# A change to a kernel

A Trainium2 kernel in raw Bass. Each change is traced through the code before it is run; then its result is given, and at the end why.

## The inputs

From the reference program:

~~~python
D_MODEL = 1024
BATCH = 1
SEQ = 256
DEPTH = 2
GRID_W = 64
CTX_LEN = 256
EPS = 1e-6
F_FLOOR = 1e-20
N_MOD = 6
HG_WIDTH = 512
HG_HEADS = 4
HG_DIM = HG_WIDTH // HG_HEADS
CHUNK = 16
SC_WIDTH = 512
SC_HALF = SC_WIDTH // 2
CONV_W = 3
IN_COLS = 5 * HG_WIDTH + 3 * SC_WIDTH
SPLITS = tuple(HG_WIDTH * i for i in range(1, 6)) + (5 * HG_WIDTH + SC_WIDTH, 5 * HG_WIDTH + 2 * SC_WIDTH)
PEER_HEADS = 8
PEER_QDIM = 256
PEER_HALF = PEER_QDIM // 2
N_KEYS = 128
N_EXPERTS = N_KEYS * N_KEYS
PEER_TOPK = 16
PEER_BLOCK = 128
N_MIXERS = 3
N_LAYERS_A = (DEPTH + 2) // N_MIXERS
N_LAYERS_B = (DEPTH + 1) // N_MIXERS
N_LAYERS_C = DEPTH // N_MIXERS
HEAD_DIM = 64
N_HEADS = D_MODEL // (2 * HEAD_DIM)
V_HEAD_DIM = 2 * HEAD_DIM
Q_BLOCK = 128
ROPE_THETA = 10000.0
D_FF = 4 * D_MODEL
HYENA_EMB_DIM = 33
HYENA_FILTER_ORDER = 64
HYENA_SHORT_WIDTH = 3
HYENA_DECAY_TARGET = 1e-2
HYENA_FAST_DECAY_PCT = 0.3
HYENA_SLOW_DECAY_PCT = 1.5
CONV_WIDTH = 31
NORM_EPS = 1e-6
LN_EPS = 1e-5
def setup_inputs(seed=0):
    out = dict(first_inputs(seed))
    for name, value in second_inputs(seed + 1).items():
        if name != "x":
            out[name + "_2"] = value
    return out
def setup_inputs(seed=0):
    import zlib
    import numpy as np
    out = dict(_drawn_inputs(seed))
    spreads = {}
    factors = {'ctx': 15.378,
     'c_ctx': 6.63,
     'norm_mlp_post_2': 2.872,
     'attn_lambda_2': 8.0,
     'attn_subln_2': 21.499,
     'hy_b_in_2': 4.31,
     'hy_b_short_2': 5.367,
     'hy_filt_freq_2': 3.697,
     'hy_b_out_2': 64.0,
     'norm_mix_pre_2': 2.779,
     'norm_mix_post_2': 2.839}
    for name, (base, spread) in spreads.items():
        noise = np.random.default_rng([zlib.crc32(name.encode()), seed]).standard_normal(out[name].shape)
        drawn = base * np.exp(spread * noise) if base else spread * noise
        out[name] = jnp.asarray(drawn.astype(out[name].dtype))
    for name, factor in factors.items():
        out[name] = (out[name] * factor).astype(out[name].dtype)
    return out
~~~

## The kernel

This version passes the check below. Parts that the changes do not touch are left out, as marked.

~~~python
from contextlib import ExitStack
import itertools
import numpy as np
import concourse.bass as bass
from concourse import mybir
from concourse.alu_op_type import AluOpType as ALU
ACT = mybir.ActivationFunctionType
AX = mybir.AxisListType.X
F32 = mybir.dt.float32
F32R = mybir.dt.float32r
U32 = mybir.dt.uint32
U8 = mybir.dt.uint8
P = 128
T = 256
NT = T // P
D = 1024
KT = D // P
CW = 512
# ... lines 19 to 30 left out
FF = 4096
EMB, ORDER = 33, 64
SLOTS = 6
# ... lines 34 to 37 left out
        self.eng, self.sem, self.n = eng, sem, 0
    def do(self, ins):
        self.n += 1
        ins.then_inc(self.sem, 1)
    def settle(self):
        self.eng.wait_ge(self.sem, self.n)
class Linear:
    def __init__(self, src, n, g0, e0, gens, split, m0, count):
        self.src, self.n, self.g0, self.e0, self.gens = src, n, g0, e0, gens
        self.split, self.m0 = split, m0
        self.count = count
def program(nc, A, out):
# ... lines 50 to 56 left out
    def sem(name):
        return ctx.enter_context(nc.semaphore(name))
    with ctx:
        ring = sb("ring", [P, 2, KT, CW])
        xs = sb("xs", [P, NT, D])
        cs = sb("cs", [P, NT, D])
        hA, hB = sb("hA", [P, NT, D]), sb("hB", [P, NT, D])
        hT = sb("hT", [P, KT, T])
        vec = sb("vec", [P, 3, D])
        GAIN, SCALE, SHIFT = range(3)
        GATE = SCALE
        pgate = sb("pgate", [P, D])
# ... lines 69 to 78 left out
        stat = sb("stat", [P, 16])
        eps = sb("eps", [P, 1])
        ARENA = 27776
        arena = sb("arena", [P, ARENA])
        W_HI = 2 * (FF // P) * T + NT * D
        hT_hi, hT_lo = rounded("hT_hi", [P, KT, T], "hT"), rounded("hT_lo", [P, KT, T], "hB")
        w_lo = rounded("w_lo", [P, 2, KT, CW], "ring")
        w_hi = rounded("w_hi", [P, 2, KT, CW], "arena", W_HI)
        hid_hi = rounded("hid_hi", [P, FF // P, T], "arena")
        hid_lo = rounded("hid_lo", [P, FF // P, T], "arena", FF // P * T)
        ps = ctx.enter_context(nc.psum_tensor("ps", [P, 8, 512], F32))
        spectra = nc.dram_tensor("spectra", [2, T, D], F32, kind="Internal").ap()
# ... lines 91 to 106 left out
        QUARTERS = 4
# ... lines 108 to 110 left out
        tr_low = sem("tr_low")
        sq_done = sem("sq_done")
        hid_high = sem("hid_high")
        ring_done = sem("ring_done")
        bank_free = sem("bank_free")
# ... lines 116 to 121 left out
        vec_full = sem("vec_full")
        vec_used = sem("vec_used")
        normed = sem("normed")
# ... lines 125 to 138 left out
        resid = sem("resid")
# ... lines 140 to 163 left out
        tab_in = sem("tab_in")
# ... lines 165 to 178 left out
        hid = sem("hid")
# ... lines 180 to 183 left out
        f_sin = sem("f_sin")
        f_h = sem("f_h")
        f_taps = sem("f_taps")
        filt_in = sem("filt_in")
        spec_out = sem("spec_out")
        f_pm = sem("f_pm")
        k_mm = sem("k_mm")
        k_out = sem("k_out")
        vv_ready = sem("vv_ready")
        y_freq = sem("y_freq")
# ... lines 194 to 199 stand in the diff
        plan = []
        place = [0, 0]
        counts = {False: [0, 0], True: [0, 0]}
        def linear(src, n, gens=None, split=False):
            m0, count = sum(counts[True]), []
            for c in range(n):
                slot = (place[0] + c) % 2
                counts[split][slot] += 1
                count.append(counts[split][slot])
            L = Linear(src, n, place[0], place[1], gens or n, split, m0, count)
            place[0] += n
            place[1] += L.gens
            plan.append(L)
            return L
        def chunked(w, c0=0):
            v = w.rearrange("(k p) n -> p k n", p=P)
# ... lines 216 to 222 stand in the diff
            L_mod[l] = linear(chunked(A["w_mod4"][l]), 12)
        def plan_in(m, l, order, split=False):
            w = chunked(A["w_in"][l])
            L_in[m] = linear(lambda c: w(order[c]), len(order), split=split)
# ... lines 227 to 241 left out
        plan_in(3, 1, IN_ORDER), plan_in(2, 1, [1, 2, 0], True)
        plan_out(3, 1), plan_wq(2, 1)
# ... lines 244 to 257 stand in the diff
            return [(GAIN, g), (SHIFT, mod(l, who, j)), (SCALE, mod(l, who, j + 1))]
        X, C = 0, 1
        rows = {}
# ... lines 261 to 275 left out
        rows["m_0"] = [(GAIN, A["norm_mlp_post"][0]), (GATE, mod(2, X, 5))]
        rows["n_h"] = pre(3, X, A["norm_mix_pre"][1], 0)
        rows["o_1"] = [(GAIN, A["norm_mix_post"][1]), (GATE, mod(3, X, 2)), (SHIFT, A["hy_b_out"])]
# ... lines 279 to 286 stand in the diff
                continue
            total += 16 * len(rs)
            rows_in[name] = total
# ... lines 290 to 292 left out
        turn_no = {s: j for j, s in enumerate(
            ["n_c0", "p_c0", "n_x0", "p_x0", "n_x1", "n_c1", "p_x1", "n_kv", "kc", "n_q", "q", "kx", "ao",
             "n_m0", "n_h", "vv", "n_m1"])}
        parts_of = {"n_c0": L_in[0], "n_c1": L_in[2], "n_q": L_qkv,
# ... lines 297 to 303 stand in the diff
                (2, 0, 0, NSEL), (2, 1, 0, NSEL)]
# ... lines 305 to 307 left out
        SEG_END = list(itertools.accumulate(hi - lo for _, _, lo, hi in SEGS))
# ... lines 309 to 323 left out
        for k, at in zip(PICK_ORDER[1:5], (7, 11, 15, 19)):
            PICK_SLOTS[k] = [at, at + 1, at + 2, at + 2, at + 3]
        for k, at in zip(PICK_ORDER[5:13], (70, 87, 98, 109, 120, 131, 142, 153)):
            PICK_SLOTS[k] = [at + i for i in range(5)]
        for k, at in zip(PICK_ORDER[13:16], (160, 165, 170)):
            PICK_SLOTS[k] = [at + i for i in range(5)]
        for k, at in zip(PICK_ORDER[17:], (7, 20, 33, 46, 58, 68, 78)):
# ... lines 331 to 342 left out
        TIMES = {1: Times(12, 16, 21), 3: Times(PAIRS[3], PAIRS[3] + 3, PAIRS[3] + 5)}
# ... lines 344 to 380 left out
        a.at = MAIN
# ... lines 382 to 406 left out
        assert a.at <= W_HI
        a.at = W_HI
# ... lines 409 to 419 stand in the diff
        Kf = a.take(2, NT, D)
        dft = mod_io[:, :, :].rearrange("p a b -> p (a b)").rearrange("p (c t f) -> p c t f", c=2, t=NT)
        assert a.at >= 2 * (FF // P) * T
        idft = a.take(2, NT, T)
        assert a.at <= W_HI
        a.at = W_HI
        Vf = a.take(2, NT, D)
        vNat = a.take(NT, D)
        a.at = W_HI + 2 * KT * CW
        hyb = a.take(24)
        hysw = a.take(24, 3)
        hysb = a.take(24)
# ... lines 432 to 438 stand in the diff
        f_spec = arena[:, a.at:a.at + 4 * D].rearrange("p (c d) -> p c d", c=2)
# ... lines 440 to 458 left out
        N_ATT_TABS = len(att_tabs)
# ... lines 460 to 472 left out
        N_HY_TABS = len(hy_tabs)
# ... lines 474 to 486 left out
        def wall_at(eng, n):
            eng.drain().then_inc(wall, 1)
            eng.wait_ge(wall, 4 * (n + 1))
        @block.sync
        def _(sp):
# ... lines 492 to 508 left out
            def load_rows(name):
                if name in ALT_ROWS:
                    if name == "p_c0":
                        sp.wait_ge(ring_done, L_in[0].g0 + L_in[0].n + 2)
                    else:
                        sp.wait_ge(peer_out, 5)
# ... lines 515 to 520 stand in the diff
                    sp.dma_start(vec[:, row, :], src.partition_broadcast(P)).then_inc(vec_full, 16)
            def modulation(l):
                L = L_mod[l]
                with sp.Fori(0, L.n // 2) as i:
                    for u in range(2):
                        chunk(L, i * 2 + u, i, u)
                        sp.wait_ge(mod_stored[u], i * 16 + 16 * (6 * l + 1))
                        sp.dma_start(mod_io[0:2, u, :], A["b_mod4"][l, bass.ds(i * (2 * CW) + u * CW, CW)].partition_broadcast(2)
                                     ).then_inc(bias_in[u], 16)
            def modulated(l):
                for s in range(2):
                    sp.wait_ge(mod_stored[s], 16 * (6 * (l + 1) + 1))
# ... lines 533 to 584 left out
            load_rows("o_0")
            weights(L_ao)
# ... lines 587 to 594 stand in the diff
            load_rows("n_m1")
            weights(L_up[1])
            load_rows("m_1")
            weights(L_down[1])
        @block.tensor
        def _(pe):
            pe.sem_inc(ring_done, 2)
            def enter(L, u, i=0, e=None):
                g = L.g0 + u
                if L.split:
                    pe.wait_ge(low_done, i * (2 * QUARTERS) + QUARTERS * (L.m0 + u + 1))
                else:
                    pe.wait_ge(ring_full[g % 2], i * 16 + 16 * L.count[u])
                if e is not None:
                    pe.wait_ge(bank_free, i * 2 + (e + 1))
                return g % 2
# ... lines 611 to 623 left out
            def split_products(out_, stationary, moving, first, last):
                pe.matmul(out_, stationary[0], moving[0], start=first, stop=False)
                pe.matmul(out_, stationary[0], moving[1], start=False, stop=False)
                return pe.matmul(out_, stationary[1], moving[0], start=False, stop=last)
            def split_tokens_chunk(s, e, lhs, k0, first, last):
                for t in range(NT):
                    for k in range(KT):
                        ts = slice(t * P, (t + 1) * P)
                        mm = split_products(ps[:, 2 * (e % 2) + t, :], [x[:, k0 + k, ts] for x in lhs],
                                            [w[:, s, k, :] for w in (w_hi, w_lo)], first and k == 0, last and k == KT - 1)
                mm.then_inc(ring_done, 1)
# ... lines 635 to 641 left out
            def features(L, rhs, c0=0):
                if L.n - c0 >= 4 and (L.n - c0) % 2 == 0:
                    with pe.Fori(0, (L.n - c0) // 2) as i:
                        for u in range(2):
                            s = enter(L, c0 + u, i, L.e0 + c0 + u)
                            if L.split:
                                split_features_chunk(s, L.e0 + u)
                            else:
                                features_chunk(s, L.e0 + c0 + u, rhs)
                else:
                    for c in range(c0, L.n):
                        features_chunk(enter(L, c, 0, L.e0 + c), L.e0 + c, rhs)
            def tokens(L, lhs):
                if L.n >= 4:
                    with pe.Fori(0, L.n // 2) as i:
                        for u in range(2):
                            s = enter(L, u, i, L.e0 + u)
                            if L.split:
                                split_tokens_chunk(s, L.e0 + u, (hT_hi, hT_lo), 0, True, True)
                            else:
                                tokens_chunk(s, L.e0 + u, lhs)
                else:
                    for c in range(L.n):
                        tokens_chunk(enter(L, c, 0, L.e0 + c), L.e0 + c, lhs)
# ... lines 666 to 679 left out
            def turned(name):
                pe.wait_ge(tr_out, 4 * (turn_no[name] + 1))
                if name in parts_of:
                    pe.wait_ge(tr_low, 4 * (low_no[name] + 1))
            def turn_norm(name):
                turn(name, norm_buf[name], normed, lambda t: NT * norm_no[name] + t + 1)
                turned(name)
# ... lines 687 to 699 left out
            def turn_tile(name, src, t):
                r = turn_no[name]
                pe.wait_ge(normed, NT * norm_no[name] + t + 1)
                pe.wait_ge(tr_out, 4 * r)
                for half in range(2):
                    turn_quarter(src, r, 2 * t + half, 4 + 2 * t + half)
            def tile_turned(name, t):
                pe.wait_ge(tr_out, 4 * turn_no[name] + 2 * t + 2)
# ... lines 708 to 996 left out
            def scores(j):
# ... lines 998 to 1001 left out
                for half in range(2):
# ... lines 1003 to 1017 stand in the diff
                        pe.wait_ge(k_out, 2 * n + part)
# ... lines 1019 to 1120 left out
            turn("kx", kxN, heads_in, lambda t: NT + t + 1)
            pe.wait_ge(tr_out, 4 * (turn_no["kx"] + 1))
# ... lines 1123 to 1135 stand in the diff
                for half in range(2):
                    for j in range(4):
# ... lines 1138 to 1143 left out
            pe.wait_ge(tab_in, 16 * (N_ATT_TABS + N_HY_TABS))
            for b in range(KT):
                o = ps[:, 4 + b // 2, (b % 2) * T:(b % 2 + 1) * T]
                for part in range(2):
                    for ft in range(NT):
                        mm = pe.matmul(o, Yf[:, part, ft, b * P:(b + 1) * P], idft[:, part, ft, :],
# ... lines 1150 to 1159 stand in the diff
            roots = [0]
            def root(col):
                roots[0] += 1
                act.wait_ge(ms_ready, roots[0])
                act.activation(stat[:, col:col + NT], stat[:, col:col + NT], ACT.Sqrt, bias=eps[:, 0:1]).then_inc(root_ready, 1)
            def turn_norm(name):
                root(0)
                turn_parts(name)
            act.sem_inc(bank_free, 2)
            for s in range(2):
                act.sem_inc(mod_stored[s], 16)
# ... lines 1171 to 1174 left out
            def chunk_there(L, c):
                act.wait_ge(ring_done, L.g0 + c + 3)
            def copy_features(L, c, dst, func=ACT.Copy):
                chunk_there(L, c)
                act.activation(dst.rearrange("p b t -> p (b t)"), pair(L.e0 + c), func).then_inc(bank_free, 1)
            def copy_tokens(L, c, dst):
# ... lines 1181 to 1189 stand in the diff
            def turn(name, dst):
                r = turn_no[name]
                for q in range(4):
                    t, half = q // 2, q % 2
                    act.wait_ge(tr_done, 4 * r + q + 1)
                    act.activation(dst[:, 4 * half:4 * half + 4, t * P:(t + 1) * P],
                                   ps[:, 4 + q, :].rearrange("p (j t) -> p j t", j=4), ACT.Copy).then_inc(tr_out, 1)
# ... lines 1197 to 1206 left out
            def turn_copy(name, dst, q, bank):
                t, half = q // 2, q % 2
                act.wait_ge(tr_done, 4 * turn_no[name] + q + 1)
                act.activation(dst[:, 4 * half:4 * half + 4, t * P:(t + 1) * P],
                               ps[:, bank, :].rearrange("p (j t) -> p j t", j=4), ACT.Copy).then_inc(tr_out, 1)
# ... lines 1212 to 1275 left out
            def turn_tile(name, t):
                root_tile(t)
                for half in range(2):
                    turn_copy(name, hT, 2 * t + half, 4 + 2 * t + half)
# ... lines 1280 to 1379 left out
            def filter_pieces():
                for j in range(3):
# ... lines 1382 to 1385 left out
                    act.activation(f_x[0:ORDER, :], ps[0:ORDER, 0, 0:T], ACT.Identity, scale=f_b[0:ORDER, 3:4],
                                   bias=f_b[0:ORDER, 4 + j:5 + j]).then_inc(f_lin, 1)
# ... lines 1388 to 1397 left out
            def attention():
                for j in range(NT * AH):
# ... lines 1400 to 1403 left out
                    for half in range(2):
                        act.activation(prob[:, par, half, :], ps[:, b + half, :], ACT.Exp, scale=AD ** -0.5,
                                       bias=a_small[:, par, half:half + 1],
                                       accum_out=a_small[:, par, 2 + half:3 + half]).then_inc(s_exp, 1)
# ... lines 1408 to 1411 left out
                act.activation(ao_ms, ao_ms, ACT.Sqrt, scale=1.0 / P, bias=eps[:, 0:1]).then_inc(ao_root, 1)
            def attention_out(j):
# ... lines 1414 to 1417 left out
                act.activation(aT[:, par].rearrange("p a b -> p (a b)"), ps[:, par, :], ACT.Copy).then_inc(a_out, 1)
# ... lines 1419 to 1427 stand in the diff
                    sq = hid_sq[:, c % 2, :]
                    chunk_there(L, c)
                    if c >= 2:
                        act.wait_ge(hid, n - 1)
                    act.activation(sq, pair(L.e0 + c), ACT.Relu).then_inc(bank_free, 1)
                    act.wait_ge(bank_free, L.e0 + c + 3)
                    act.activation(sq, sq, ACT.Square).then_inc(sq_done, 1)
# ... lines 1435 to 1450 stand in the diff
                yield FIRST_PAIRS
                for half in range(2):
                    turn_copy("n_c1", hT_hi, half, 4 + half)
# ... lines 1454 to 1508 left out
            act.activation(stat[:, 8:10], stat[:, 8:10], ACT.Exp).then_inc(lam_exps, 1)
            turn("q", qT)
# ... lines 1511 to 1529 stand in the diff
                for b in range(4):
                    j = 4 * c + b
                    ins = act.activation(zT[:, j, :], ps[:, 2 * (e % 2) + b // 2, (b % 2) * T:(b % 2 + 1) * T],
                                         ACT.Identity, bias=hyb[:, j:j + 1])
                ins.then_inc(bank_free, 1)
                after(L_hin, c)
            r = turn_no["vv"]
            for q in range(4):
# ... lines 1538 to 1547 stand in the diff
            roots = [0]
            dve.wait_ge(first_in, 16 * N_FIRST)
# ... lines 1550 to 1568 left out
            def squares(src, col, junk):
                for t in range(NT):
                    ins = dve.tensor_tensor_reduce(junk[:, t, :], src[:, t, :], src[:, t, :], 1.0 / D, 0.0, ALU.mult,
# ... lines 1572 to 1578 left out
            def rms(src, col, junk):
                squares(src, col, junk)
                inverse(col)
# ... lines 1582 to 1589 left out
            def norm_rows(v):
                st.do(dve.scalar_tensor_tensor(v[:, SCALE, :], v[:, SCALE, :], 1.0, v[:, GAIN, :], ALU.add, ALU.mult))
                st.settle()
# ... lines 1593 to 1598 left out
            def rows_done(name):
                dve.wait_ge(normed, NT * (norm_no[name] + 1))
                dve.sem_inc(vec_used, 1)
            def gated_tile(name, L, dst, tmp, t, done):
                dve.wait_ge(vec_full, rows_in[name])
                for c in range(2):
                    e, cols = L.e0 + c, slice(c * CW, (c + 1) * CW)
# ... lines 1606 to 1609 left out
                    ins = dve.tensor_tensor(tmp[:, t, cols], ps[:, 2 * (e % 2) + t, :], vec[:, GATE, cols], ALU.mult)
# ... lines 1611 to 1623 left out
            def weigh_tile(n, t, bank):
                ts = slice(t * P, (t + 1) * P)
# ... lines 1626 to 1632 left out
            def peer_entry(name, gate, p, dst, done):
                L, v = L_out[{0: 0, 2: 3}[p]], alt_rows[name]
                dve.wait_ge(alt_full, rows_in[name])
# ... lines 1636 to 1639 left out
                run(pick((p, 0, 0)))
                gated_tile(gate, L, dst, hA, 1, done)
# ... lines 1642 to 1650 stand in the diff
                                      ALU.subtract).then_inc(low_done, 1)
            def turn_low(name, quarters=range(4)):
                for q in quarters:
                    to = (slice(None), slice(4 * (q % 2), 4 * (q % 2) + 4), slice(q // 2 * P, (q // 2 + 1) * P))
                    dve.wait_ge(tr_out, 4 * turn_no[name] + q + 1)
                    dve.tensor_tensor(hT_lo[to], ps[:, 4 + q, :].rearrange("p (j t) -> p j t", j=4), hT_hi[to].bitcast(F32),
                                      ALU.subtract).then_inc(tr_low, 1)
# ... lines 1658 to 1692 left out
            def norm(name, src):
                rms(src, 0, norm_buf[name])
                norm_scale(name, src)
                norm_shift(name)
                turn_parts(name)
# ... lines 1698 to 1705 left out
            def gated_chunk(name, L, c, tmp):
                dve.wait_ge(vec_full, rows_in[name])
                cols = slice(c * CW, (c + 1) * CW)
# ... lines 1709 to 1713 left out
            def residual(name, L, dst, tmp):
                dve.wait_ge(bank_free, L.e0 + 2 + 2)
                st.settle()
                for t in range(NT):
                    ins = dve.tensor_tensor(dst[:, t, :], dst[:, t, :], tmp[:, t, :], ALU.add)
                    if t < NT - 1:
                        st.do(ins)
                ins.then_inc(resid, 1)
                dve.wait_ge(resid, resid_no[name] + 1)
                dve.sem_inc(vec_used, 1)
            def gated(name, L, dst, tmp):
# ... lines 1725 to 1746 stand in the diff
                B = 1 << l
                def halves(b):
# ... lines 1749 to 1760 left out
                for d in range(2):
                    left, right = [v[:, :, 0] for v in halves((SF, SB)[d])]
                    ins = dve.tensor_tensor(left, left, right, ALU.mult)
# ... lines 1764 to 1785 left out
            def diagonal(count):
                dve.wait_ge(lev_mm, count)
                for t in range(NT):
                    ins = dve.tensor_tensor(att[:, t, :, t * P:(t + 1) * P],
# ... lines 1790 to 2180 left out
            for j in range(NT * AH):
# ... lines 2182 to 2192 left out
                dve.scalar_tensor_tensor(prob[:, par, 0, :], prob[:, par, 1, :], a_small[:, par, 3:4], prob[:, par, 0, :],
                                         ALU.mult, ALU.add).then_inc(a_ready, 1)
# ... lines 2195 to 2198 left out
            dve.wait_ge(ao_norm, NT * AH)
            for t in range(NT):
# ... lines 2201 to 2212 stand in the diff
                    dve.tensor_tensor(hid_lo[:, hs, :].rearrange("p b t -> p (b t)"), hid_sq[:, c % 2, :],
                                      hid_hi[:, hs, :].rearrange("p b t -> p (b t)").bitcast(F32), ALU.subtract).then_inc(hid, 1)
# ... lines 2215 to 2226 stand in the diff
                    st.do(dve.tensor_scalar(zc[:, j, :], zT[:, j, :], hysw[:, j, 1:2], hysb[:, j:j + 1], ALU.mult, ALU.add))
                st.settle()
                for tap in (0, 2):
                    to = slice(1, T) if tap == 0 else slice(0, T - 1)
                    fr = slice(0, T - 1) if tap == 0 else slice(1, T)
                    for j in range(4 * c, 4 * c + 4):
                        st.do(dve.scalar_tensor_tensor(zc[:, j, to], zT[:, j, fr], hysw[:, j, tap:tap + 1], zc[:, j, to],
                                                       ALU.mult, ALU.add))
                    st.settle()
                after(L_hin, c)
            x0, x1, vg = zc[:, 0:8, :], zc[:, 8:16, :], zc[:, 16:24, :]
            dve.tensor_tensor(vg, vg, x1, ALU.mult).then_inc(vv_ready, 1)
            dve.wait_ge(k_out, 4)
            dve.wait_ge(tab_in, 16 * (N_ATT_TABS + N_HY_TABS + 1))
            kr, ki, vr, vs = Kf[:, 0], Kf[:, 1], Vf[:, 0], Vf[:, 1]
            st.do(dve.tensor_tensor(Yf[:, 0], vr, kr, ALU.mult))
            st.do(dve.tensor_tensor(ytmp, vs, ki, ALU.mult))
            st.settle()
            st.do(dve.tensor_tensor(Yf[:, 0], Yf[:, 0], ytmp, ALU.add))
# ... lines 2246 to 2251 left out
            for b in range(KT):
                st.do(dve.scalar_tensor_tensor(vg[:, b, :], vg[:, b, :], hyd[:, b:b + 1],
# ... lines 2254 to 2274 stand in the diff
            for dst, src in first_consts:
                pool.dma_start(dst, src).then_inc(first_in, 16)
            for dst, src in consts:
                pool.dma_start(dst, src).then_inc(consts_in, 16)
            for j, (p, t, n, seg) in enumerate(SELS):
# ... lines 2280 to 2286 left out
                if j == 4:
                    pool.wait_ge(vec_used, stage_no["p_c0"] + 1)
                    pool.wait_ge(st_done, 1)
                if j == SEG_END[4] + (-SEG_END[4]) % SLOTS:
                    pool.wait_ge(vec_used, stage_no["p_x1"] + 1)
                pool.sem_inc(gathers_sent, 1)
                at = bass.IndirectOffsetOnAxis(ap=eidx[:, p % 2, t, n:n + 1], axis=0)
                pool.indirect_dma_start(uv[:, j % SLOTS, :], None, A["peer_uv"], at).then_inc(uv_full[j % SLOTS], 16)
# ... lines 2295 to 2310 stand in the diff
    c["eps"] = np.full((P, 1), EPS, f32)
# ... lines 2312 to 2370 left out
    arrays, A = {}, {}
# ... lines 2372 to 2374 left out
        A[name] = nc.dram_tensor("in_" + name, v.shape, mybir.dt.from_np(v.dtype), kind="ExternalInput").ap()
# ... lines 2376 to 2379 left out
~~~

## The check

Each version is built for the chip and then run in the instruction-level simulator with its race detector on. The run must end, and the outputs must be finite and agree with the reference within bounds. A version can fail by a data race, a semaphore race, a deadlock, NaN or inf, wrong values, a read of memory that it has not written, or a refusal by the build. The simulator fills memory that was never written with NaN and refuses most reads of bytes that still belong to an earlier tile.

## Change 1, to the kernel above

~~~diff
--- before.py
+++ after.py
@@ -194,6 +194,13 @@
         conv_mm = sem("conv_mm")
         stored = sem("stored")
         wall = sem("wall")
+        y_mm = sem("y_mm")
+        y_sum = sem("y_sum")
+        y_root = sem("y_root")
+        x_ready = sem("x_ready")
+        x_root = sem("x_root")
+        post_full = sem("post_full")
+        post_used = sem("post_used")
         ms_ready = sem("ms_ready")
         root_ready = sem("root_ready")
         dve_step, act_step, pool_step = sem("dve_step"), sem("act_step"), sem("pool_step")
@@ -216,7 +223,10 @@
             return lambda c: v[:, :, bass.ds(c * CW + c0 * CW, CW)]
         def chunked_deep(w):
             v = w.rearrange("(g k p) n -> g p k n", k=KT, p=P)
-            return lambda c: v[c % 4, :, :, (c // 4) * CW:(c // 4 + 1) * CW]
+            return lambda c: v[c // 2, :, :, (1 - c % 2) * CW:(2 - c % 2) * CW]
+        def chunked_back(w):
+            v = w.rearrange("(k p) n -> p k n", p=P)
+            return lambda c: v[:, :, (1 - c) * CW:(2 - c) * CW]
         L_mod, L_in, L_out, L_wq = {}, {}, {}, {}
         IN_ORDER = [1, 2, 3, 0, 5, 7, 6, 4]
         def plan_mod(l):
@@ -244,14 +254,17 @@
         plan_mod(3)
         L_kv = linear(chunked(A["attn_w_qkv"], 2), 4)
         L_qkv = linear(chunked(A["attn_w_qkv"]), 6, split=True)
-        L_ao = linear(chunked(A["attn_w_out"]), 2)
+        L_ao = linear(chunked_back(A["attn_w_out"]), 2)
         L_up, L_down = {}, {}
         L_up[0] = linear(chunked(A["w_mlp_in"][0]), 8, split=True)
         L_down[0] = linear(chunked_deep(A["w_mlp_out"][0]), 8, 2, split=True)
         L_hin = linear(chunked(A["hy_w_in"]), 6, split=True)
-        L_hout = linear(chunked(A["hy_w_out"]), 2)
+        L_hout = linear(chunked_back(A["hy_w_out"]), 2)
         L_up[1] = linear(chunked(A["w_mlp_in"][1]), 8, split=True)
         L_down[1] = linear(chunked_deep(A["w_mlp_out"][1]), 8, 2, split=True)
+        STAGES = [(L_ao, "o_0", "n_m0", L_up[0]), (L_down[0], "m_0", "n_h", L_hin),
+                  (L_hout, "o_1", "n_m1", L_up[1]), (L_down[1], "m_1", None, None)]
+        assert all(L.e0 % 2 for L, *_ in STAGES)
         def mod(l, who, j):
             return mods[l, who, j * D:(j + 1) * D]
         def pre(l, who, g, j):
@@ -279,8 +292,10 @@
         rows["n_m1"] = pre(3, X, A["norm_mlp_pre"][1], 3)
         rows["m_1"] = [(GAIN, A["norm_mlp_post"][1]), (GATE, mod(3, X, 5))]
         ALT_ROWS = ["p_c0", "p_x1"]
+        POST_ROWS = ["o_0", "m_0", "o_1", "m_1"]
+        post_in = dict(zip(POST_ROWS, itertools.accumulate(16 * len(rows[name]) for name in POST_ROWS)))
         stage_no, rows_in, total = {}, {}, 0
-        for j, (name, rs) in enumerate(rows.items()):
+        for j, (name, rs) in enumerate((name, rs) for name, rs in rows.items() if name not in POST_ROWS):
             stage_no[name] = j
             if name in ALT_ROWS:
                 rows_in[name] = 16 * len(rs) * (ALT_ROWS.index(name) + 1)
@@ -297,7 +312,7 @@
                     "n_m0": L_up[0], "n_h": L_hin, "n_m1": L_up[1]}
         low_no = {s: j for j, s in enumerate(parts_of)}
         resid_no = {s: j for j, s in enumerate(
-            ["r_c0", "r_x0", "r_x1", "final", "o_0", "m_0", "o_1", "m_1"])}
+            ["r_c0", "r_x0", "r_x1", "final"])}
         PARTS = 4
         HQ, NQ = PH // PARTS, NSEL // PARTS
         SEGS = [(0, 0, 0, NSEL), (0, 1, 0, NQ), (1, 0, 0, NSEL), (1, 1, 0, NSEL), (0, 1, NQ, NSEL),
@@ -409,11 +424,9 @@
         prob = a.take(2, 2, 2 * T)
         aT = a.take(2, 4, P)
         oN = a.take(NT, D)
-        yA = oN
         a = Area()
         a.at = 2 * (FF // P) * T
         hid_sq = cs
-        yM = cs
         a = Area()
         zT = a.take(24, T)
         zc = a.take(24, T)
@@ -432,7 +445,15 @@
         hyd = a.take(KT)
         Yf = zT.rearrange("p a b -> p (a b)")[:, 0:2 * NT * D].rearrange("p (c t d) -> p c t d", c=2, t=NT)
         ytmp = zT.rearrange("p a b -> p (a b)")[:, 2 * NT * D:3 * NT * D].rearrange("p (t d) -> p t d", t=NT)
-        yH = Vf[:, 0]
+        yH = cs
+        assert a.at <= ARENA - D
+        post_row = {GAIN: pgate[:, :], GATE: arena[:, ARENA - D:], SHIFT: arena[:, W_HI - D:W_HI]}
+        def y_tile(k, t):
+            if k == 2:
+                return yH[:, t, :].rearrange("p (c f) -> p c f", c=2)
+            return ps[:, 0:4, :].rearrange("p (c t) f -> p c t f", t=NT)[:, :, t, :]
+        def y_junk(k, t):
+            return (Kf[:, 1] if k == 2 else cs)[:, t, :]
         a = Area()
         taps = a.take(NT, 2 * D)
         f_sum = a.take(NT, D)
@@ -515,6 +536,12 @@
                     for row, src in rows[name]:
                         sp.dma_start(alt_rows[name][:, row, :], src.partition_broadcast(P)).then_inc(alt_full, 16)
                     return
+                if name in POST_ROWS:
+                    if name != "o_0":
+                        sp.wait_ge(post_used, POST_ROWS.index(name))
+                    for row, src in rows[name]:
+                        sp.dma_start(post_row[row], src.partition_broadcast(P)).then_inc(post_full, 16)
+                    return
                 if stage_no[name]:
                     sp.wait_ge(vec_used, stage_no[name])
                 for row, src in rows[name]:
@@ -587,8 +614,8 @@
             load_rows("n_m0")
             weights(L_up[0])
             load_rows("m_0")
+            load_rows("n_h")
             weights(L_down[0])
-            load_rows("n_h")
             weights(L_hin)
             load_rows("o_1")
             weights(L_hout)
@@ -1003,15 +1030,57 @@
                     ds_ = slice(half * AD, (half + 1) * AD)
                     mm = pe.matmul(ps[:, b + half, :], qT[ds_, h, t * P:(t + 1) * P], kT[ds_, h, :], start=True, stop=True)
                 mm.then_inc(s_mm, 1)
-            def mlp(i):
-                turn_norm(f"n_m{i}")
-                features(L_up[i], hT)
+            def out_tokens(L):
+                for t in range(NT):
+                    for c in range(2):
+                        e, s = L.e0 + c, (L.g0 + c) % 2
+                        if t == 0:
+                            enter(L, c, 0, e)
+                        for k in range(KT):
+                            mm = pe.matmul(ps[:, 2 * (e % 2) + t, :], hT[:, k, t * P:(t + 1) * P], ring[:, s, k, :],
+                                           start=k == 0, stop=k == KT - 1)
+                        if t == NT - 1:
+                            mm.then_inc(ring_done, 1)
+                    if t == 0:
+                        mm.then_inc(y_mm, 1)
+            def down_part(L, c, t):
+                e, s, g = L.e0 + c % 2, (L.g0 + c) % 2, c // 2
+                ts = slice(t * P, (t + 1) * P)
+                for k in range(KT):
+                    mm = split_products(ps[:, 2 * (e % 2) + t, :], [x[:, KT * g + k, ts] for x in (hid_hi, hid_lo)],
+                                        [w[:, s, k, :] for w in (w_hi, w_lo)], g == 0 and k == 0, g == 3 and k == KT - 1)
+                return mm
+            def down(i):
                 L = L_down[i]
-                for c in range(8):
-                    e = L.e0 + c // 4
-                    s = enter(L, c, 0, e if c % 4 == 0 else None)
-                    pe.wait_ge(hid, 8 * i + min(2 * (c % 4) + 2, 8))
-                    split_tokens_chunk(s, e, (hid_hi, hid_lo), KT * (c % 4), c % 4 == 0, c % 4 == 3)
+                for c in range(6):
+                    enter(L, c, 0, L.e0 + c if c < 2 else None)
+                    pe.wait_ge(hid, 8 * i + 2 * (c // 2) + 2)
+                    down_part(L, c, 0)
+                    down_part(L, c, 1).then_inc(ring_done, 1)
+                enter(L, 6)
+                pe.wait_ge(hid, 8 * i + 8)
+                down_part(L, 6, 0)
+                enter(L, 7)
+                down_part(L, 7, 0).then_inc(y_mm, 1)
+                down_part(L, 6, 1).then_inc(ring_done, 1)
+                down_part(L, 7, 1).then_inc(ring_done, 1)
+            def split_features_tile(s, e, t):
+                ts = slice(t * P, (t + 1) * P)
+                for b in range(4):
+                    o = ps[:, 2 * (e % 2) + b // 2, (b % 2) * T + t * P:(b % 2) * T + (t + 1) * P]
+                    for k in range(KT):
+                        mm = split_products(o, [w[:, s, k, b * P:(b + 1) * P] for w in (w_hi, w_lo)],
+                                            [x[:, k, ts] for x in (hT_hi, hT_lo)], k == 0, k == KT - 1)
+                return mm
+            def tile_split(name, t):
+                tile_turned(name, t)
+                pe.wait_ge(tr_low, 4 * low_no[name] + 2 * t + 2)
+            def next_features(k):
+                L, _, name, N = STAGES[k]
+                turn_tile(name, hA, 0)
+                turn_tile(name, hA, 1)
+                turned(name)
+                features(N, hT, 0)
             def spectrum(basis, srcs, n):
                 for part in range(2):
                     if n or part:
@@ -1123,13 +1192,11 @@
             attention()
             turn("ao", oN, ao_norm, lambda t: NT * AH + t + 1)
             pe.wait_ge(tr_out, 4 * (turn_no["ao"] + 1))
-            tokens(L_ao, hT)
-            wall_at(pe, 1)
-            mlp(0)
-            wall_at(pe, 2)
+            out_tokens(L_ao)
+            next_features(0)
+            down(0)
             pe.wait_ge(tab_in, 16 * (N_ATT_TABS + N_HY_TABS))
-            turn_norm("n_h")
-            features(L_hin, hT)
+            next_features(1)
             r = turn_no["vv"]
             pe.wait_ge(vv_ready, 1)
             for t in range(NT):
@@ -1150,10 +1217,9 @@
                                        start=part == 0 and ft == 0, stop=part == 1 and ft == NT - 1)
             mm.then_inc(conv_mm, 1)
             pe.wait_ge(vv_ready, 2)
-            tokens(L_hout, hT)
-            wall_at(pe, 3)
-            mlp(1)
-            wall_at(pe, 4)
+            out_tokens(L_hout)
+            next_features(2)
+            down(1)
         @block.scalar
         def _(act):
             st = Steps(act, act_step)
@@ -1181,9 +1247,9 @@
                 chunk_there(L, c)
                 e = L.e0 + c
                 act.activation(dst, ps[:, 2 * (e % 2):2 * (e % 2) + 2, :], ACT.Copy).then_inc(bank_free, 1)
-            def split_high(L, c):
+            def split_high(L, c, quarters=range(QUARTERS)):
                 s = (L.g0 + c) % 2
-                for q in range(QUARTERS):
+                for q in quarters:
                     ks = slice(q * KT // QUARTERS, (q + 1) * KT // QUARTERS)
                     act.wait_ge(part_full[s][q], 16 * L.count[c])
                     act.activation(w_hi[:, s, ks, :], ring[:, s, ks, :], ACT.Copy).then_inc(high_done, 1)
@@ -1419,9 +1485,44 @@
                 act.wait_ge(ao_mm, j + 1)
                 act.activation(rope_tmp[:, par * P:(par + 1) * P], ps[:, 2 + par, 0:P], ACT.Square,
                                accum_out=ao_ms[:, j:j + 1]).then_inc(ao_sq, 1)
+            def y_root_tile(k, t):
+                L = STAGES[k][0]
+                if k == 2:
+                    act.wait_ge(y_sum, t + 1)
+                elif t == 0:
+                    act.wait_ge(y_mm, k + 1)
+                else:
+                    act.wait_ge(ring_done, L.g0 + L.n + 2)
+                st.do(act.activation(y_junk(k, t).rearrange("p (c f) -> p c f", c=2), y_tile(k, t), ACT.Square,
+                                     accum_out=stat[:, 2 + t:3 + t]))
+                st.settle()
+                act.activation(stat[:, 2 + t:3 + t], stat[:, 2 + t:3 + t], ACT.Sqrt, scale=1.0 / D,
+                               bias=eps[:, 0:1]).then_inc(y_root, 1)
+            def x_root_tile(k, t):
+                act.wait_ge(x_ready, NT * k + t + 1)
+                st.do(act.activation(y_junk(k, t), xs[:, t, :], ACT.Square, accum_out=stat[:, t:t + 1]))
+                st.settle()
+                act.activation(stat[:, t:t + 1], stat[:, t:t + 1], ACT.Sqrt, scale=1.0 / D,
+                               bias=eps[:, 0:1]).then_inc(x_root, 1)
+            def turn_tile_high(name, t):
+                for half in range(2):
+                    turn_copy(name, hT_hi, 2 * t + half, 4 + 2 * t + half)
+            def out_stage(k):
+                _, _, name, N = STAGES[k]
+                y_root_tile(k, 0)
+                if name is None:
+                    y_root_tile(k, 1)
+                    return
+                x_root_tile(k, 0)
+                split_high(N, 0, (0, 1, 2))
+                y_root_tile(k, 1)
+                turn_tile_high(name, 0)
+                split_high(N, 0, (3,))
+                x_root_tile(k, 1)
+                turn_tile_high(name, 1)
+                split_high(N, 1)
             def mlp(i):
                 stream = [(L, c) for L in (L_up[i], L_down[i]) for c in range(8)]
-                turn_norm(f"n_m{i}")
                 L = L_up[i]
                 for c in range(8):
                     n = 8 * i + c
@@ -1435,16 +1536,8 @@
                     act.wait_ge(sq_done, n + 1)
                     act.activation(hid_hi[:, 4 * c:4 * c + 4, :].rearrange("p b t -> p (b t)"), sq, ACT.Copy).then_inc(hid_high, 1)
                     split_high(*stream[c + 2])
-                L = L_down[i]
                 for c in range(2, 8):
-                    split_high(L, c)
-                    if c in (5, 7):
-                        b = 0 if c == 5 else 1
-                        act.wait_ge(ring_done, L.g0 + 4 * b + 3 + 3)
-                        e = L.e0 + b
-                        act.activation(yM[:, :, b * CW:(b + 1) * CW], ps[:, 2 * (e % 2):2 * (e % 2) + 2, :],
-                                       ACT.Copy).then_inc(bank_free, 1)
-                root(2)
+                    split_high(L_down[i], c)
             def context_tile():
                 yield FIRST_PAIRS - 3
                 root_tile(0)
@@ -1511,19 +1604,15 @@
             turn("kx", kT[:, :, T:2 * T])
             attention()
             turn("ao", hT)
-            for c in range(2):
-                copy_tokens(L_ao, c, yA[:, :, c * CW:(c + 1) * CW])
-            root(2)
-            wall_at(act, 1)
+            out_stage(0)
             mlp(0)
-            wall_at(act, 2)
+            out_stage(1)
             act.wait_ge(tab_in, 16 * (N_ATT_TABS + N_HY_TABS))
             def spectrum(dst, n):
                 for part in range(2):
                     act.wait_ge(k_mm, 2 * n + part + 1)
                     act.activation(dst[:, part].rearrange("p t (c d) -> p (t c) d", c=2), ps[:, 4:8, :],
                                    ACT.Copy).then_inc(k_out, 1)
-            turn_norm("n_h")
             for c in range(6):
                 chunk_there(L_hin, c)
                 e = L_hin.e0 + c
@@ -1538,10 +1627,9 @@
                 act.wait_ge(tr_done, 4 * r + q + 1)
                 act.activation(vNat[:, q // 2, (q % 2) * 512:(q % 2 + 1) * 512], ps[:, 4 + q, :], ACT.Copy).then_inc(tr_out, 1)
             spectrum(Vf, 1)
-            root(2)
-            wall_at(act, 3)
+            out_stage(2)
             mlp(1)
-            wall_at(act, 4)
+            out_stage(3)
         @block.vector
         def _(dve):
             st = Steps(dve, dve_step)
@@ -1642,9 +1730,9 @@
                 squares_tile(dst, 1, hA)
                 norm_tile(name, dst, 1, v)
                 rows_done(name)
-            def split_low(L, c):
+            def split_low(L, c, quarters=range(QUARTERS)):
                 s = (L.g0 + c) % 2
-                for q in range(QUARTERS):
+                for q in quarters:
                     ks = slice(q * KT // QUARTERS, (q + 1) * KT // QUARTERS)
                     dve.wait_ge(high_done, QUARTERS * (L.m0 + c) + q + 1)
                     dve.tensor_tensor(w_lo[:, s, ks, :], ring[:, s, ks, :], w_hi[:, s, ks, :].bitcast(F32),
@@ -1725,22 +1813,67 @@
                 for c in range(2):
                     gated_chunk(name, L, c, tmp)
                 residual(name, L, dst, tmp)
-            def post(name, y):
-                dve.wait_ge(vec_full, rows_in[name])
-                rms(y, 2, hA)
-                st.do(dve.tensor_tensor(vec[:, GAIN, :], vec[:, GAIN, :], vec[:, GATE, :], ALU.mult))
-                st.settle()
-                for t in range(NT):
-                    st.do(dve.scalar_tensor_tensor(hA[:, t, :], y[:, t, :], stat[:, 2 + t:3 + t], vec[:, GAIN, :],
-                                                   ALU.mult, ALU.mult))
-                st.settle()
-                for t in range(NT):
-                    ins = dve.tensor_tensor(xs[:, t, :], xs[:, t, :], hA[:, t, :], ALU.add)
-                    if t < NT - 1:
-                        st.do(ins)
-                ins.then_inc(resid, 1)
-                dve.wait_ge(resid, resid_no[name] + 1)
-                dve.sem_inc(vec_used, 1)
+            def halves_of(row):
+                return row.rearrange("p (c f) -> p c f", c=2)
+            def add_out_bias(t):
+                L = STAGES[2][0]
+                if t == 0:
+                    dve.wait_ge(y_mm, 3)
+                else:
+                    dve.wait_ge(ring_done, L.g0 + L.n + 2)
+                ins = dve.tensor_tensor(y_tile(2, t), y_tile(0, t), halves_of(post_row[SHIFT]), ALU.add)
+                if t == 0:
+                    ins.then_inc(y_sum, 1)
+                else:
+                    ins.then_inc(bank_free, 2)
+                    dve.wait_ge(bank_free, L.e0 + 2 + 2)
+                    dve.sem_inc(y_sum, 1)
+            def post_tile(k, t):
+                L = STAGES[k][0]
+                if k == 2:
+                    add_out_bias(t)
+                dve.wait_ge(y_root, NT * k + t + 1)
+                st.do(dve.reciprocal(stat[:, 2 + t:3 + t], stat[:, 2 + t:3 + t]))
+                st.settle()
+                ins = dve.scalar_tensor_tensor(halves_of(hA[:, t, :]), y_tile(k, t), stat[:, 2 + t:3 + t],
+                                               halves_of(post_row[GAIN]), ALU.mult, ALU.mult)
+                if t == NT - 1 and k != 2:
+                    ins.then_inc(bank_free, 2)
+                    dve.wait_ge(bank_free, L.e0 + 2 + 2)
+                else:
+                    st.do(ins)
+                    st.settle()
+                dve.tensor_tensor(xs[:, t, :], xs[:, t, :], hA[:, t, :], ALU.add).then_inc(x_ready, 1)
+            def next_norm_tile(k, t):
+                name = STAGES[k][2]
+                dve.wait_ge(x_root, NT * k + t + 1)
+                st.do(dve.reciprocal(stat[:, t:t + 1], stat[:, t:t + 1]))
+                st.settle()
+                st.do(dve.scalar_tensor_tensor(hA[:, t, :], xs[:, t, :], stat[:, t:t + 1], vec[:, SCALE, :], ALU.mult, ALU.mult))
+                st.settle()
+                dve.tensor_tensor(hA[:, t, :], hA[:, t, :], vec[:, SHIFT, :], ALU.add).then_inc(normed, 1)
+            def out_stage(k):
+                _, own, name, N = STAGES[k]
+                dve.wait_ge(post_full, post_in[own])
+                st.do(dve.tensor_tensor(post_row[GAIN], post_row[GAIN], post_row[GATE], ALU.mult))
+                st.settle()
+                if name is not None:
+                    dve.wait_ge(vec_full, rows_in[name])
+                    norm_rows(vec)
+                post_tile(k, 0)
+                if name is None:
+                    post_tile(k, 1)
+                    return
+                next_norm_tile(k, 0)
+                split_low(N, 0, (0, 1, 2))
+                post_tile(k, 1)
+                dve.sem_inc(post_used, 1)
+                turn_low(name, (0, 1))
+                next_norm_tile(k, 1)
+                split_low(N, 0, (3,))
+                turn_low(name, (2, 3))
+                rows_done(name)
+                split_low(N, 1)
             def flat(b):
                 return b.rearrange("p h t -> p (h t)")
             def scan_update(l, queries, last):
@@ -2201,12 +2334,9 @@
                 o = oN[:, t, :].rearrange("p (h d) -> p h d", h=AH)
                 r = ao_ms.rearrange("p (h t) -> p t h", t=NT)[:, t, :].unsqueeze(2).to_broadcast([P, AH, P])
                 dve.tensor_tensor(o, o, r, ALU.mult).then_inc(ao_norm, 1)
-            dve.wait_ge(bank_free, L_ao.e0 + 2 + 2)
-            post("o_0", yA)
-            wall_at(dve, 1)
+            out_stage(0)
             def mlp(i):
                 stream = [(L, c) for L in (L_up[i], L_down[i]) for c in range(8)]
-                norm(f"n_m{i}", xs)
                 for c in range(8):
                     hs = slice(4 * c, 4 * c + 4)
                     dve.wait_ge(hid_high, 8 * i + c + 1)
@@ -2215,12 +2345,9 @@
                     split_low(*stream[c + 2])
                 for L, c in stream[10:]:
                     split_low(L, c)
-                dve.wait_ge(bank_free, L_down[i].e0 + 2 + 2)
-                post(f"m_{i}", yM)
             mlp(0)
-            wall_at(dve, 2)
+            out_stage(1)
             dve.wait_ge(tab_in, 16 * (N_ATT_TABS + N_HY_TABS))
-            norm("n_h", xs)
             for c in range(6):
                 dve.wait_ge(bank_free, L_hin.e0 + c + 3)
                 for j in range(4 * c, 4 * c + 4):
@@ -2254,21 +2381,9 @@
                                                ps[:, 4 + b // 2, (b % 2) * T:(b % 2 + 1) * T], ALU.mult, ALU.add))
             st.settle()
             dve.tensor_tensor(hT[:, :, :], vg, x0, ALU.mult).then_inc(vv_ready, 1)
-            dve.wait_ge(vec_full, rows_in["o_1"])
-            for c in range(2):
-                cols = slice(c * CW, (c + 1) * CW)
-                e = L_hout.e0 + c
-                dve.wait_ge(ring_done, L_hout.g0 + c + 3)
-                for t in range(NT):
-                    ins = dve.tensor_tensor(yH[:, t, cols], ps[:, 2 * (e % 2) + t, :], vec[:, SHIFT, cols], ALU.add)
-                    if t < NT - 1:
-                        st.do(ins)
-                ins.then_inc(bank_free, 1)
-            dve.wait_ge(bank_free, L_hout.e0 + 2 + 2)
-            post("o_1", yH)
-            wall_at(dve, 3)
+            out_stage(2)
             mlp(1)
-            wall_at(dve, 4)
+            out_stage(3)
         @block.gpsimd
         def _(pool):
             st = Steps(pool, pool_step)
@@ -2295,16 +2410,16 @@
             wall_at(pool, 0)
             for dst, src in att_tabs:
                 pool.dma_start(dst, src).then_inc(tab_in, 16)
-            wall_at(pool, 1)
+            pool.wait_ge(y_mm, 1)
             for dst, src in hy_tabs:
                 pool.dma_start(dst, src).then_inc(tab_in, 16)
-            wall_at(pool, 2)
             pool.wait_ge(spec_out, 32)
+            pool.wait_ge(ring_done, L_down[0].g0 + L_down[0].n + 2)
             pool.dma_start(Kf, spectra.rearrange("c (t p) d -> p c t d", p=P)).then_inc(tab_in, 16)
-            for n in (3, 4):
-                wall_at(pool, n)
-            pool.dma_start(out.rearrange("b (t p) d -> p (b t) d", p=P), xs[:, :, :]).then_inc(stored, 16)
-            pool.wait_ge(stored, 16)
+            for t in range(NT):
+                pool.wait_ge(x_ready, NT * 3 + t + 1)
+                pool.dma_start(out.rearrange("b (t p) d -> p (b t) d", p=P)[:, t, :], xs[:, t, :]).then_inc(stored, 16)
+            pool.wait_ge(stored, 32)
 def tables():
     f32 = np.float32
     c = {"ident": np.eye(P, dtype=f32), "mean_mat": np.full((P, P), 1.0 / P, f32)}
~~~

### Trace

1. Hunks in order.
 - Seven semaphores added (`y_mm`, `y_sum`, `y_root`, `x_ready`, `x_root`, `post_full`, `post_used`).
 - `chunked_deep` reordered; `chunked_back` added for `L_ao`, `L_hout`; `STAGES` and an odd-`e0` assert.
 - Post rows leave the `vec` accounting: `post_in`, `stage_no`, `rows_in`, `resid_no`.
 - `yA`, `yM` go; `yH = cs`; `post_row` in `pgate`, arena tail and `W_HI - D`; `y_tile`, `y_junk`.
 - SP: post loads, `n_h` before `L_down[0]`.
 - PE: `out_tokens`, `down`, `next_features`; walls 1-4 removed.
 - ACT and DVE: staged per-tile post and norm; partial `split_high`/`split_low`.
 - Pool: `y_mm`, `ring_done`, `x_ready` replace walls; output per tile.

2. Arena bytes, in fp32 columns. `zT` and `zc` end at 12288, `Kf` at 16384, `idft` at 17408, and `W_HI` = 16384 + 2048 = 18432. SHIFT is 17408..18432, just past `idft`. `w_hi` ends at 26624; `hyb`, `hysw`, `hysb`, `hyd` add 24+72+24+8 = 128, giving 26752. `assert a.at <= ARENA - D` is 27776 - 1024 = 26752, met exactly. GATE starts there. The attention area above `W_HI` is `prob`, `aT`, `oN`, ending at 23552.

3. Does the unguarded `o_0` load overwrite `pgate` or the tail while PEER still uses them? SP gets there after `weights(L_qkv)`, whose last chunk needs an earlier qkv chunk released by PE. Those products need `n_q` turned, so DVE has finished `p_x1` before. The aliases in lines 382 to 406 are left out; on the printed lines it closes.

4. Column order. With `e0` odd, chunk c=0 goes to `2 * (e % 2) + t` = banks 2,3 and c=1 to 0,1. `chunked_back` gives c=0 columns 512..1023, so banks 0/2 for t=0 are first half/second half, as `y_tile` reads. For `down`, even c is the second half, g = c//2, and `KT * g + k` matches `v[c // 2]`. The parity is guarded by the assert; part of the plan is left out, but the 3-chunk `plan_in` is the only odd one printed.

5. PSUM groups in `down`: c=0 and 1, t=0 and 1 open four groups in four banks, each `start` only at g=0, k=0 and stopped at g=3. The Trainium skill's PSUM page says a second first-matmul in the same bank would clear the bits; here each bank has one group. `hid` waits for c=0,2,4,6 are 2,4,6,8 (plus 8i), two up-chunks per eight blocks. It closes.

6. Does reading tile 0 collide with PE on tile 1? After `y_mm`, PE writes only banks 1 and 3 while ACT and DVE read 0 and 2. For k=0, 1 and 3 ACT reads 0/2, then `y_root` lets DVE read them; ACT reads 1/3 only after `ring_done >= L.g0 + L.n + 2`, and DVE follows `y_root`. For k=2 DVE reads 0/2 after `y_mm` and 1/3 after `ring_done`, and ACT reads `cs`. Turns use banks 4-7. The TensorE page says matmuls complete in program order, so the increment on the last tile-0 matmul covers both halves. No shared bank.

7. Ring and bank counts. `out_tokens` releases c=0 then c=1 on t=1; `down` releases 6 then 7. `bank_free` rises by 2 on the tile-1 read, making L.e0+4; `next_features` needs N.e0+1 = L.e0+3 and then L.e0+4. `enter` in `down` wants e0+1 and e0+2. ACT's next increment comes after PE has turned the tile 1 that DVE normalises after its own wait. No foreign increment can satisfy that wait.

8. Is `then_inc(bank_free, 2)` legal on a VectorE instruction? The overview says compute semaphores step by 1, in a line contrasting them with DMA's 16. The passing code steps by 2 only through `sem_inc`, which is a different instruction. No printed line settles a refusal, so this stays a residual risk.

9. Row semaphores. `post_in` is 32, 64, 112, 144. `m_0` waits `post_used` 1, `o_1` 2, `m_1` 3; DVE raises it at the end of `post_tile(k,1)`, where `dve.wait_ge(bank_free, ...)` or `settle` has already confirmed the GAIN read, so the bare `sem_inc` is sound. `vec_used` is raised by `rows_done` only for the stages still numbered. `n_h` early needs only `n_m0` done, before `mlp(0)`.

10. Deadlock in the stage, trip k=0. ACT: y0, x0, high 0-2, y1, turn 0, high 3, x1, turn 1, high chunk 1. DVE: post0, norm0, low 0-2, post1, low-turn 0-1, norm1, low 3, low-turn 2-3, rows, low chunk 1. x0 needs post0; post1 needs y1; turn 0 needs norm0 and PE past `out_tokens`; norm1 needs x1, which needs post1; turn 1 needs norm1. Weights for N chunk 0 need L chunk 0 (or 6) released, which PE does unaided. No cycle. k=1 and k=2 have the same shape; k=3 returns after y1 and post1.

11. Scratch and same-engine order. `cs` as junk at k=1: DVE's `hid_sq` reads precede `hid` 8, then PE, then `y_mm`. At k=2 `cs` holds y, and junk is `Kf[:, 1]`, whose last DVE read precedes `vv_ready` 2. `Kf` falls inside `hid_lo`, rewritten only after `hid_high`. ACT settles between Square and Sqrt. DVE: the post product is settled or waited on through `bank_free`; xs is re-read after `x_root`. The y_sum for t=1 is raised after the `bank_free` wait confirms the write.

12. `hT_hi` overwrites `hT`: ACT's turn copies come after y1, hence after all `L_ao`/`L_hout` matmuls. `w_hi` at k=0 overlies `oN`, read by PE before `y_mm`; at k=2 it overlies `Vf` and `vNat`, consumed before `vv_ready` 2. `yH` has left `Vf`. Banks 4-7 at `n_m1`: DVE's convolution reads settle before `vv_ready` 2.

13. Pool. `hy_tabs` after `y_mm` 1: all attention work precedes `ao_norm`, the turn, and PE's tile 0. The `Kf` load waits for all of `L_down[0]`, freeing 12288..16384. Can its `tab_in` increment stand in for a table's? The tables are issued at `y_mm` 1, a whole MLP earlier; no wait orders them strictly, so a small semaphore doubt stays. It existed identically between wall 2 and those waits, and the new gate is no earlier than PE's end of `down(0)`.

14. Removed pairs: ACT loses four `root(2)` and three `root(0)`; DVE loses four `rms` in `post` and three in `norm`, so `ms_ready` and `root_ready` match. All four engines lose walls 1 to 4. `x_ready` reaches 7 and 8 in stage 3, as Pool waits, and `stored` reaches 32.

15. `weights` is left out; `chunked_back` slices with a Python expression, fine for an unrolled n=2. New operands are legal: one PSUM input per VectorE instruction, and fp32 throughout.

16. The forecast is a pass. The riskiest new access is reading banks 0 and 2 while PE fills 1 and 3, closed by `mm.then_inc(y_mm, 1)` after both tile-0 halves. Residual risks are the increment by 2, `tab_in`, and aliases in unseen lines.

Verdict before the run: it passes the check (chance of passing: 73 in 100).

### Result

The version failed with a semaphore race.

~~~text
SemaphoreRace: Pool (I-22467) increments semaphore 172:tab_in from 160 to 176 and is not ordered after PE (I-6771)'s wait for it >= 160, which can be met by Pool (I-22459) (incremented it to 80), Pool (I-22460) (incremented it to 96), Pool (I-22461) (incremented it to 112), Pool (I-22462) (incremented it to 128), Pool (I-22463) (incremented it to 144), Pool (I-22464) (incremented it to 160) and also by Pool (I-22460) (incremented it to 96), Pool (I-22461) (incremented it to 112), Pool (I-22462) (incremented it to 128), Pool (I-22463) (incremented it to 144), Pool (I-22464) (incremented it to 160) and this update: on hardware the wait may pass after either.
~~~

## Why change 1 failed

Another version passed the same check. Against the failing version (the hunks that bear on the fault; 6 others are left out):

~~~diff
--- before.py
+++ after.py
@@ -186,6 +186,7 @@
         f_taps = sem("f_taps")
         filt_in = sem("filt_in")
         spec_out = sem("spec_out")
+        spec_in = sem("spec_in")
         f_pm = sem("f_pm")
         k_mm = sem("k_mm")
         k_out = sem("k_out")
@@ -2364,7 +2366,7 @@
             x0, x1, vg = zc[:, 0:8, :], zc[:, 8:16, :], zc[:, 16:24, :]
             dve.tensor_tensor(vg, vg, x1, ALU.mult).then_inc(vv_ready, 1)
             dve.wait_ge(k_out, 4)
-            dve.wait_ge(tab_in, 16 * (N_ATT_TABS + N_HY_TABS + 1))
+            dve.wait_ge(spec_in, 16)
             kr, ki, vr, vs = Kf[:, 0], Kf[:, 1], Vf[:, 0], Vf[:, 1]
             st.do(dve.tensor_tensor(Yf[:, 0], vr, kr, ALU.mult))
             st.do(dve.tensor_tensor(ytmp, vs, ki, ALU.mult))
@@ -2415,7 +2417,7 @@
                 pool.dma_start(dst, src).then_inc(tab_in, 16)
             pool.wait_ge(spec_out, 32)
             pool.wait_ge(ring_done, L_down[0].g0 + L_down[0].n + 2)
-            pool.dma_start(Kf, spectra.rearrange("c (t p) d -> p c t d", p=P)).then_inc(tab_in, 16)
+            pool.dma_start(Kf, spectra.rearrange("c (t p) d -> p c t d", p=P)).then_inc(spec_in, 16)
             for t in range(NT):
                 pool.wait_ge(x_ready, NT * 3 + t + 1)
                 pool.dma_start(out.rearrange("b (t p) d -> p (b t) d", p=P)[:, t, :], xs[:, t, :]).then_inc(stored, 16)
~~~

Pool adds 16 to `tab_in` for every table and then, through the `Kf` load, once more. That load is gated by `pool.wait_ge(spec_out, 32)` and `ring_done` reaching `L_down[0].g0 + L_down[0].n + 2`, which PE grants at the end of `down(0)`. PE's `pe.wait_ge(tab_in, 16 * (N_ATT_TABS + N_HY_TABS))` comes only after that. Nothing orders the load after the wait or after the tables have landed. The message gives the arithmetic: I-22459 to I-22464 take the count from 64 to 160. Without I-22459, five of them plus I-22467 also make 64 + 80 + 16 = 160. I-6771 is likely the wait straight after `down(0)`.

The earlier kernel had the same shared semaphore and the same wait. It also had wall 2, where Pool's `eng.drain().then_inc(wall, 1)` followed the table loads and preceded both. The drain probably made the checker order the tables.

The repair creates `spec_in`, moves the `Kf` load's increment onto it, and makes DVE wait `spec_in` for 16. That is a cure: 160 now needs every table. A chip could be harmed. The Trainium skill's DMA page says nothing orders DMAs across engines and reports stale reads when in-flight DMAs share a semaphore. Here the tables have a whole MLP to land, so harm is possible rather than certain; not run.

The trace in hindsight. Step 13 met the fault and dismissed it. It asked "Can its `tab_in` increment stand in for a table's?" and answered that "no wait orders them strictly". It then wrote that the doubt "existed identically between wall 2 and those waits". That equivalence was assumed. Wall 2 put a Pool drain, met by all four engines, between the `hy_tabs` loads and both the `Kf` load and PE's wait; the change deletes it.

The remark that the new gate is "no earlier than PE's end of `down(0)`" points the wrong way: PE's wait stands after `down(0)`, so a gate at its end cannot put the load behind the wait. The time of a whole MLP orders nothing. The sum of five tables plus the `Kf` load, against the threshold, would have shown two sets of increments meeting one wait.

Step 14 counted the deleted walls as matched and never listed what each had ordered. Step 16 ranked this as residual when step 13 had already found no order.

To carry over. When a barrier is removed between DMAs that share a semaphore, check for each wait whether a later DMA's increment could replace a missing earlier one. The order of such increments must come from a wait or, as at wall 2, a Pool drain, not from elapsed work.
